# Placement of the last hidden-chunk transpose and the next pair's gathers among the expert down-projection matmuls

A Trainium2 kernel in raw Bass, reviewed for correctness before it was run.

## The reference

~~~python
import math
import jax, jax.numpy as jnp
from jax import lax
import numpy as np
D_MODEL = 1024
BATCH = 1
SEQ = 256
DEPTH = 2
CTX_LEN = 256
GRID_W = 64
W_FOURIER = D_MODEL // 2
N_FOURIER_GROUPS = 4
W_SSM = D_MODEL // 2
SSM_GROUP = 16
N_SSM_GROUPS = W_SSM // SSM_GROUP
SSM_STATE = 64
DT_MIN = 1e-3
DT_MAX = 1e-1
D_FF = ((8 * D_MODEL // 3 + 255) // 256) * 256
N_EXPERTS = 8
TOP_K = 2
D_FF_EXPERT = 7 * D_MODEL // 2
N_DENSE = (DEPTH + 1) // 2
N_MOE = DEPTH // 2
OFF_SSM = W_FOURIER
OFF_GA = W_FOURIER + W_SSM
OFF_GB = OFF_GA + D_MODEL
IN_COLS = OFF_GB + D_MODEL
EPS = 1e-6
POS_BASE = 10000.0
kernel_name = 'fourier_s5_gated_moe_diffusion_block'
def rmsnorm(x, g):
    xf = x.astype(jnp.float32)
    y = xf * lax.rsqrt(jnp.mean(xf * xf, axis=-1, keepdims=True) + EPS)
    return (y * g.astype(jnp.float32)).astype(x.dtype)
def sincos_2d(rows, dim, dtype):
    t = jnp.arange(rows * GRID_W)
    r = (t // GRID_W).astype(jnp.float32)
    col = (t % GRID_W).astype(jnp.float32)
    quarter = dim // 4
    omega = 1.0 / (POS_BASE ** (jnp.arange(quarter, dtype=jnp.float32) / quarter))
    ar = r[:, None] * omega
    ac = col[:, None] * omega
    return jnp.concatenate([jnp.sin(ar), jnp.cos(ar), jnp.sin(ac), jnp.cos(ac)], axis=-1).astype(dtype)
def adaln(cond, w_mod, b_mod):
    return jnp.split(jax.nn.silu(cond) @ w_mod + b_mod, 6, axis=-1)
def fourier_mix(u):
    b, n, _ = u.shape
    ug = u.reshape(b, n, N_FOURIER_GROUPS, W_FOURIER // N_FOURIER_GROUPS).astype(jnp.float32)
    y = jnp.fft.fft2(ug, axes=(1, 3), norm='ortho').real
    return y.reshape(b, n, W_FOURIER).astype(u.dtype)
def zoh_discretise(a_re, a_im, log_dt, b_re, b_im):
    lam = lax.complex(a_re.astype(jnp.float32), a_im.astype(jnp.float32))
    dt = jnp.exp(log_dt.astype(jnp.float32))[:, None]
    lam_dt = lam * dt
    lam_bar = jnp.exp(lam_dt)
    b_mat = lax.complex(b_re.astype(jnp.float32), b_im.astype(jnp.float32))
    b_bar = ((lam_bar - 1.0) / lam)[..., None] * b_mat
    return lam_dt, lam_bar, b_bar
def _scan_op(e1, e2):
    a1, b1 = e1
    a2, b2 = e2
    return a1 * a2, a2 * b1 + b2
def diag_scan(bu, lam_bar, lam_dt, h0):
    n = bu.shape[1]
    a = jnp.broadcast_to(lam_bar, bu.shape)
    _, h = lax.associative_scan(_scan_op, (a, bu), axis=1)
    if h0 is not None:
        steps = jnp.arange(1, n + 1, dtype=jnp.float32)[:, None, None]
        h = h + jnp.exp(lam_dt[None] * steps)[None] * h0[:, None]
    return h
def s5_branch(u_ctx, u_lat, a_re, a_im, log_dt, b_re, b_im, c_re, c_im, d_skip, need_ctx):
    dtype = u_lat.dtype
    def groups(u):
        return u.reshape(u.shape[0], u.shape[1], N_SSM_GROUPS, SSM_GROUP).astype(jnp.float32)
    uc = groups(u_ctx)
    ul = groups(u_lat)
    d = d_skip.astype(jnp.float32).reshape(N_SSM_GROUPS, SSM_GROUP)
    y_lat = d * ul
    y_ctx = d * uc
    for direction in range(2):
        rev = direction == 1
        flip = (lambda t: jnp.flip(t, axis=1)) if rev else (lambda t: t)
        lam_dt, lam_bar, b_bar = zoh_discretise(a_re[direction], a_im[direction], log_dt[direction],
                                                b_re[direction], b_im[direction])
        c_mat = lax.complex(c_re[direction].astype(jnp.float32), c_im[direction].astype(jnp.float32))
        bu_c = jnp.einsum('blgh,gph->blgp', flip(uc).astype(jnp.complex64), b_bar)
        h_c = diag_scan(bu_c, lam_bar, lam_dt, None)
        bu_l = jnp.einsum('blgh,gph->blgp', flip(ul).astype(jnp.complex64), b_bar)
        h_l = diag_scan(bu_l, lam_bar, lam_dt, h_c[:, -1])
        y_lat = y_lat + flip(jnp.einsum('blgp,ghp->blgh', h_l, c_mat).real)
        if need_ctx:
            y_ctx = y_ctx + flip(jnp.einsum('blgp,ghp->blgh', h_c, c_mat).real)
    def finish(y):
        return jax.nn.gelu(y).reshape(y.shape[0], y.shape[1], W_SSM).astype(dtype)
    return (finish(y_ctx) if need_ctx else None), finish(y_lat)
def merge_branches(p, y_s, w_four, w_glu_a, w_glu_b, w_out):
    g_a = jax.nn.sigmoid(p[..., OFF_GA:OFF_GB])
    g_b = jax.nn.sigmoid(p[..., OFF_GB:])
    y_a = fourier_mix(p[..., :OFF_SSM]) @ w_four
    y_b = (y_s @ w_glu_a) * jax.nn.sigmoid(y_s @ w_glu_b)
    return (g_a * y_a + g_b * y_b) @ w_out
def token_mixer(a_ctx, a_lat, w_in, w_four, a_re, a_im, log_dt, b_re, b_im, c_re, c_im,
                d_skip, w_glu_a, w_glu_b, w_out, need_ctx):
    p_lat = a_lat @ w_in
    if need_ctx:
        p_ctx = a_ctx @ w_in
        s_ctx = p_ctx[..., OFF_SSM:OFF_GA]
    else:
        p_ctx = None
        s_ctx = a_ctx @ w_in[:, OFF_SSM:OFF_GA]
    y_ctx, y_lat = s5_branch(s_ctx, p_lat[..., OFF_SSM:OFF_GA], a_re, a_im, log_dt,
                             b_re, b_im, c_re, c_im, d_skip, need_ctx)
    out_lat = merge_branches(p_lat, y_lat, w_four, w_glu_a, w_glu_b, w_out)
    out_ctx = merge_branches(p_ctx, y_ctx, w_four, w_glu_a, w_glu_b, w_out) if need_ctx else None
    return out_ctx, out_lat
def swiglu(t, w_gate, w_up, w_down):
    return (jax.nn.silu(t @ w_gate) * (t @ w_up)) @ w_down
def moe_swiglu(t, w_router, b_router, w_gate, w_up, w_down):
    b, n, d = t.shape
    tok = t.reshape(b * n, d)
    logits = (tok @ w_router).astype(jnp.float32) + b_router.astype(jnp.float32)
    top_v, top_i = lax.top_k(logits, TOP_K)
    top_w = jax.nn.softmax(top_v, axis=-1)
    combine = jnp.sum(jax.nn.one_hot(top_i, N_EXPERTS, dtype=jnp.float32) * top_w[..., None], axis=1)
    combine = combine.astype(tok.dtype)
    out = jnp.zeros_like(tok)
    for e in range(N_EXPERTS):
        out = out + combine[:, e:e + 1] * swiglu(tok, w_gate[e], w_up[e], w_down[e])
    return out.reshape(b, n, d)
def channel_mixer(l, t, ffn_w_gate, ffn_w_up, ffn_w_down,
                  moe_w_router, moe_b_router, moe_w_gate, moe_w_up, moe_w_down):
    i = l // 2
    if l % 2 == 0:
        return swiglu(t, ffn_w_gate[i], ffn_w_up[i], ffn_w_down[i])
    return moe_swiglu(t, moe_w_router[i], moe_b_router[i], moe_w_gate[i], moe_w_up[i], moe_w_down[i])
def setup_inputs(seed: int = 0) -> dict:
    key = jax.random.key(seed)
    ks = jax.random.split(key, 32)
    f32 = jnp.float32
    def nrm(k, shape, scale):
        return scale * jax.random.normal(k, shape, f32)
    G, P, H = N_SSM_GROUPS, SSM_STATE, SSM_GROUP
    a_im_init = math.pi * jnp.arange(P, dtype=f32)
    return {
        'x': nrm(ks[0], (BATCH, SEQ, D_MODEL), 1.0),
        'c': nrm(ks[1], (BATCH, D_MODEL), 1.0),
        'ctx': nrm(ks[2], (BATCH, CTX_LEN, D_MODEL), 1.0),
        'c_ctx': nrm(ks[3], (D_MODEL,), 1.0),
        'w_mod': nrm(ks[4], (DEPTH, D_MODEL, 6 * D_MODEL), 0.5 * D_MODEL ** -0.5),
        'b_mod': nrm(ks[5], (DEPTH, 6 * D_MODEL), 0.02),
        'norm1_g': 1.0 + nrm(ks[6], (DEPTH, D_MODEL), 0.02),
        'norm2_g': 1.0 + nrm(ks[7], (DEPTH, D_MODEL), 0.02),
        'w_in': nrm(ks[8], (DEPTH, D_MODEL, IN_COLS), D_MODEL ** -0.5),
        'w_four': nrm(ks[9], (DEPTH, W_FOURIER, D_MODEL), W_FOURIER ** -0.5),
        'ssm_a_re': -0.5 + nrm(ks[10], (DEPTH, 2, G, P), 0.01),
        'ssm_a_im': a_im_init + nrm(ks[11], (DEPTH, 2, G, P), 0.01),
        'ssm_log_dt': jax.random.uniform(ks[12], (DEPTH, 2, G), f32, math.log(DT_MIN), math.log(DT_MAX)),
        'ssm_b_re': nrm(ks[13], (DEPTH, 2, G, P, H), (2 * H) ** -0.5),
        'ssm_b_im': nrm(ks[14], (DEPTH, 2, G, P, H), (2 * H) ** -0.5),
        'ssm_c_re': nrm(ks[15], (DEPTH, 2, G, H, P), (2 * P) ** -0.5),
        'ssm_c_im': nrm(ks[16], (DEPTH, 2, G, H, P), (2 * P) ** -0.5),
        'ssm_d': nrm(ks[17], (DEPTH, W_SSM), 1.0),
        'w_glu_a': nrm(ks[18], (DEPTH, W_SSM, D_MODEL), W_SSM ** -0.5),
        'w_glu_b': nrm(ks[19], (DEPTH, W_SSM, D_MODEL), W_SSM ** -0.5),
        'w_out': nrm(ks[20], (DEPTH, D_MODEL, D_MODEL), D_MODEL ** -0.5),
        'ffn_w_gate': nrm(ks[21], (N_DENSE, D_MODEL, D_FF), D_MODEL ** -0.5),
        'ffn_w_up': nrm(ks[22], (N_DENSE, D_MODEL, D_FF), D_MODEL ** -0.5),
        'ffn_w_down': nrm(ks[23], (N_DENSE, D_FF, D_MODEL), D_FF ** -0.5),
        'moe_w_router': nrm(ks[24], (N_MOE, D_MODEL, N_EXPERTS), D_MODEL ** -0.5),
        'moe_b_router': nrm(ks[25], (N_MOE, N_EXPERTS), 0.01),
        'moe_w_gate': nrm(ks[26], (N_MOE, N_EXPERTS, D_MODEL, D_FF_EXPERT), D_MODEL ** -0.5),
        'moe_w_up': nrm(ks[27], (N_MOE, N_EXPERTS, D_MODEL, D_FF_EXPERT), D_MODEL ** -0.5),
        'moe_w_down': nrm(ks[28], (N_MOE, N_EXPERTS, D_FF_EXPERT, D_MODEL), D_FF_EXPERT ** -0.5),
        'final_g': 1.0 + nrm(ks[29], (D_MODEL,), 0.02),
    }
def reference(x, c, ctx, c_ctx, w_mod, b_mod, norm1_g, norm2_g, w_in, w_four,
              ssm_a_re, ssm_a_im, ssm_log_dt, ssm_b_re, ssm_b_im, ssm_c_re, ssm_c_im, ssm_d,
              w_glu_a, w_glu_b, w_out, ffn_w_gate, ffn_w_up, ffn_w_down,
              moe_w_router, moe_b_router, moe_w_gate, moe_w_up, moe_w_down, final_g):
    rows = x.shape[1] // GRID_W
    h = x + sincos_2d(rows, D_MODEL, x.dtype)[None]
    z = ctx
    for l in range(DEPTH):
        need_ctx = l < DEPTH - 1
        sh1, sc1, g1, sh2, sc2, g2 = [m[:, None, :] for m in adaln(c, w_mod[l], b_mod[l])]
        csh1, csc1, cg1, csh2, csc2, cg2 = adaln(c_ctx, w_mod[l], b_mod[l])
        a_lat = rmsnorm(h, norm1_g[l]) * (1.0 + sc1) + sh1
        a_ctx = rmsnorm(z, norm1_g[l]) * (1.0 + csc1) + csh1
        o_ctx, o_lat = token_mixer(a_ctx, a_lat, w_in[l], w_four[l],
                                   ssm_a_re[l], ssm_a_im[l], ssm_log_dt[l],
                                   ssm_b_re[l], ssm_b_im[l], ssm_c_re[l], ssm_c_im[l], ssm_d[l],
                                   w_glu_a[l], w_glu_b[l], w_out[l], need_ctx)
        h = h + g1 * o_lat
        f_lat = rmsnorm(h, norm2_g[l]) * (1.0 + sc2) + sh2
        h = h + g2 * channel_mixer(l, f_lat, ffn_w_gate, ffn_w_up, ffn_w_down,
                                   moe_w_router, moe_b_router, moe_w_gate, moe_w_up, moe_w_down)
        if need_ctx:
            z = z + cg1 * o_ctx
            f_ctx = rmsnorm(z, norm2_g[l]) * (1.0 + csc2) + csh2
            z = z + cg2 * channel_mixer(l, f_ctx, ffn_w_gate, ffn_w_up, ffn_w_down,
                                        moe_w_router, moe_b_router, moe_w_gate, moe_w_up, moe_w_down)
    return rmsnorm(h, final_g)
_drawn_inputs = setup_inputs
def setup_inputs(seed=0):
    import zlib
    import numpy as np
    out = dict(_drawn_inputs(seed))
    spreads = {}
    factors = {'ctx': 64.0,
     'c_ctx': 64.0,
     'norm1_g': 8.0,
     'norm2_g': 3.573,
     'ssm_a_re': 64.0,
     'ssm_a_im': 43.576,
     'ssm_log_dt': 46.744,
     'ssm_b_re': 46.864,
     'ssm_b_im': 42.56,
     'ssm_c_re': 59.64,
     'ssm_c_im': 46.112,
     'moe_b_router': 4.614,
     'final_g': 8.531}
    for name, (base, spread) in spreads.items():
        noise = np.random.default_rng([zlib.crc32(name.encode()), seed]).standard_normal(out[name].shape)
        drawn = base * np.exp(spread * noise) if base else spread * noise
        out[name] = __import__('jax').numpy.asarray(drawn.astype(out[name].dtype))
    for name, factor in factors.items():
        out[name] = (out[name] * factor).astype(out[name].dtype)
    return out
~~~

## The kernel before

This version passed the check below.

Parts that the change does not touch are left out, as marked.

~~~python
from contextlib import ExitStack
import numpy as np
import concourse.bass as bass
from concourse import mybir
F32 = mybir.dt.float32
F32R = mybir.dt.float32r
I32 = mybir.dt.int32
U32 = mybir.dt.uint32
ALU = mybir.AluOpType
ACT = mybir.ActivationFunctionType
AX = mybir.AxisListType
P = 128
D = 1024
KD = D // P
CTX = 256
SEQ = 256
NT = CTX + SEQ
DEPTH = 2
WF = 512
MB = WF // P
CHUNK = 8
NCH = NT // CHUNK
ST = 64
SG = 16
FF = 2816
FB = FF // P
PARTS = (12, 10)
NE = 8
FE = 3584
FCH = FE // 512
EPS = 1e-6
RING = 3
MRING = 3
SLOT = 4096
PLACES = KD // 2 * (SEQ // 64 + 64)
NLAG = 2 * CHUNK - 1
GW = NLAG * SG
ADA_TILES = 12 * DEPTH
MOD_BATCH = (4, 8, 12, ADA_TILES)
FFN_MOD = 12
MOD_TILE = (0, 1, 2, 3, 4, 5, 7, 10, 11, 12, 13, 14)
MOD_BEHIND = (1, 2, 3, 4, 5, 6, 7, 10, 12, 13, 14, 15)
PAIR_TILE = (2, 4, 6, 11, 13, 15)
ROWS_TILE = (4, 11, 15)
ITS = 2 * MB
NBP = 5
READ_BUF = ((3, 2, 0, 1, 3, 2, 0, 1), (4, 5, 0, 1, 4, 5, 0, 1))
TURNED = ((0, 1, 2, 4, 6), (3, 5, 7))
HALF_C = NCH // 2
C_ID, C_ONE, C_SEL, C_E16, C_MC = 0, 128, 256, 264, 280
C_FIRST = 282
C_TRI, C_IOTA, C_CS, C_CN, C_SN = 282, 410, 666, 922, 1434
C_N = 1946
# ... lines 54 to 83 left out
def program(nc, a, out, bps, cks, gds, uds, yds):
    top = ExitStack()
    with top:
        def sem(name):
            return top.enter_context(nc.semaphore(name))
        def sb(stack, name, shape, dt=F32):
            return stack.enter_context(nc.sbuf_tensor(name, shape, dt))
        ps = top.enter_context(nc.psum_tensor("ps", [P, 8, 512], F32))
# ... lines 92 to 207 left out
        for part, size in enumerate(PARTS):
            for m in range(part * PARTS[0], part * PARTS[0] + size):
                ffn_keys += [("gate", 0, m), ("up", 0, m)]
            ffn_keys += [("down" + str(part), 0, m) for m in range(8)]
        dense(ffn_keys[:4], (4, 5, 6, 7))
        dense(ffn_keys[4:], (0, 1, 4, 5))
# ... lines 214 to 260 left out
        SLOT_OF = {("w_in", 0, 0): 2, ("mod", 0, 6): 1, ("w_in", 0, 4): 1, ("mod", 0, 7): 0, ("w_in", 0, 5): 0,
# ... lines 262 to 264 left out
        FFN_SLOT = (0, 2, 1)
# ... lines 266 to 271 left out
        moves = stream
        stream = [k for k in stream if k[0] not in ("pack", "toep", "ys")]
        stream_at = {k: i for i, k in enumerate(stream)}
        slot_at, use_at, before_at = [], [], []
        first = stream_at[ffn_tiles[0]]
        for i, key in enumerate(stream):
            if i < first:
                slot = SLOT_OF.get(key, i % RING)
            elif key[0] == "mod":
                slot = FFN_SLOT[2]
            elif key in ffn_tiles[0:15]:
                slot = FFN_SLOT[ffn_tiles.index(key) % 2]
            else:
# ... lines 285 to 291 left out
        for l in range(DEPTH):
# ... lines 293 to 302 left out
            for n in range(4):
                for part in range(2):
                    last_use[("ffn_down" + str(part), l, n)] = ("down" + str(part), l, 2 * n + 1)
        moe_order = [("gate", 0), ("up", 0)]
        for c in range(1, FCH):
            moe_order += [("gate", c), ("up", c), ("down", c - 1)]
        moe_order += [("down", FCH - 1)]
        moe_at = {k: i for i, k in enumerate(moe_order)}
        def tile_src(key):
# ... lines 312 to 353 left out
        G = sb(mix, "G", [P, KD, NT])
# ... lines 355 to 360 left out
        OW = sb(out0_high, "OW", [P, 2, SLOT], F32R)
# ... lines 362 to 378 left out
        GR = sb(mix, "GR", [P, 2 * SLOT])
        G2 = GR[:, 0:SLOT].rearrange("p (k t) -> p k t", k=KD)
        R3 = GR[:, SLOT:2 * SLOT]
        Q = R3.rearrange("p (a m c) -> p a m c", a=4, m=4)
# ... lines 383 to 405 left out
        H = sb(mix, "H", [P, NCH + 1, 2, 32])
# ... lines 407 to 414 left out
        BLOCKS = [("ga", 0, m) for m in range(2, 8)] + [("f", 0, m) for m in range(4)] + [("gb", 0, m) for m in range(8)]
        BLOCK_HIGH = [GA0] + [GAs[i % 4] for i in range(9)] + [GH0, GH1, GH2, GH1, GH4, GH5, GH4, GH5]
        GATES = BLOCKS.index(("gb", 0, 0))
# ... lines 418 to 434 left out
        FOUR_HIGH = [aTh0[:, 4 + m, :] for m in range(4)] + [FHs[m][:] for m in range(4)]
# ... lines 436 to 445 left out
        SQ = sb(squares, "SQ", [P, KD, NT])
# ... lines 447 to 454 left out
        FWH = [sb(ffn, "FWH0", [P, SLOT], F32R), FWH1]
# ... lines 456 to 465 left out
        WH = [sb(moe, f"WH{i}", [P, SLOT], F32R) for i in range(2)]
        WL = [sb(moe, f"WL{i}", [P, SLOT], F32R) for i in range(2)]
# ... lines 468 to 480 left out
        S = sb(moe, "S", [P, 2, 2 * P], F32R)
# ... lines 482 to 527 left out
        MISC = len(misc_order)
        FIRST = 5
        FTOK_BANK = (0, 1, 2, 4)
        TILES = len(moe_order)
        HALF = SLOT // 2
        first_pass = [("before", 0, "G", g) for g in range(4)] + [("before", 0, "W", 0)]
        for i_ in range(NE // 2):
            first_pass += [(i_,) + m_ for m_ in misc_order
                           if (i_, m_[0], m_[1]) != (0, 0, "S") and not ((i_, m_[0]) == (NE // 2 - 1, 1) and m_[1] in "WG")]
        highs0 = [m_ for m_ in first_pass if m_[2] in "TG"]
        highs = [m_ for m_ in misc_order if m_[1] in "TG"]
        def misc_use(pas, i, what, par=0):
            if pas == 0:
                u, x = first_pass.index((i, par) + what), 0
            elif isinstance(i, str):
                u, x = len(first_pass) + [("G", 0), ("G", 1), ("G", 2), ("G", 3), ("W", 0)].index(what), 0
            else:
# ... lines 545 to 552 left out
        def pairs_of(eng, pas, body):
# ... lines 554 to 556 left out
            else:
                with eng.Fori(0, NE // 2) as i:
                    body(i)
        def at_end(pas, i, par):
            return pas == 0 and (i, par) == (NE // 2 - 1, 1)
        @block.sync
        def _(sp):
            sp.dma_start(silu_c[:], a["cT"]).then_inc(cond_in, 16)
            sp.dma_start(con[:, 0:C_FIRST], a["con"][:, 0:C_FIRST]).then_inc(con_in, 16)
            def ring_load(key):
# ... lines 567 to 580 left out
                if key[0] == "ck":
                    for b in range(6):
                        sp.wait_ge(cw_stored[b], reads_stored(key[1], 4 * key[2] + 3, b))
                if before_at[n] is not None:
                    before = stream[before_at[n]]
                    if before[0] == "mod" and before[2] >= FFN_MOD:
                        sp.wait_ge(mod_step, 2 * KD * (before[2] - FFN_MOD + 1))
                    elif before[0] == "mod":
                        sp.wait_ge(mod_rows_done, before[2] + 1)
                    else:
# ... lines 591 to 620 left out
            for key in moves:
                if key[0] == "pack":
                    pack_load(key[1])
                elif key[0] == "toep":
                    toep_load(key[1])
                elif key[0] == "ys":
                    ys_move(key[1], key[2])
                else:
# ... lines 629 to 638 left out
            def expert(e, pas):
                x = e + NE * pas
                for t in range(MRING, TILES + MRING):
# ... lines 642 to 644 left out
                    if t < TILES:
                        load(t, e, x)
                    elif pas == 0:
                        load(t - TILES, e + 1, x + 1)
                    else:
# ... lines 650 to 666 left out
        def _(act):
# ... lines 668 to 705 left out
            def turned(l, n):
                mh, q = n // 4, n % 4
                b = 0 if n in TURNED[0] else 1
                BW = (BWs, BW1)[b]
# ... lines 710 to 1009 left out
            def pair(pas, i):
                for par in range(2):
# ... lines 1012 to 1017 left out
                    for t, (kind, c) in enumerate(moe_order):
                        if (kind, c) == ("down", 6) and at_end(pas, i, par):
                            continue
                        act.wait_ge(tile_done, x * TILES + t + 1)
                        if kind == "gate":
# ... lines 1023 to 1026 left out
                            if c >= 1:
                                take_high(pas, i, ("T", c - 1), hTh[:, (c - 1) % 2].rearrange("p a c -> p (a c)"), par)
                        if (kind, c) == ("up", 5) and not at_end(pas, i, par):
                            take_weights(pas, i, par, 1 - par)
                        if (kind, c) == ("up", 6):
                            if par and not at_end(pas, i, par):
                                for g in range(2):
                                    take_high(pas, i, ("G", g), xg_high(g), par)
# ... lines 1035 to 1037 left out
                            continue
                        if (kind, c, par) == ("down", 5, 1) and not at_end(pas, i, par):
                            for g in range(2, 4):
                                take_high(pas, i, ("G", g), xg_high(g), par)
                        if (kind, c) == ("down", 6) and not pas:
                            for h in range(2):
                                outputs_high(h, par)
                        if t + 2 < TILES or not at_end(pas, i, par):
                            split(t + 2, (par + t) % 2, x)
            begin(0)
# ... lines 1048 to 1066 left out
        def _(dve):
            V = nc.vector
# ... lines 1069 to 1081 left out
            BIG = 12582912.0
# ... lines 1083 to 1277 left out
            def mod_add(i, blocks):
                if i not in MOD_TILE:
                    return
                t = FFN_MOD + MOD_TILE.index(i)
# ... lines 1282 to 1413 left out
            for l in range(DEPTH):
# ... lines 1415 to 1459 left out
                UN = 8
# ... lines 1461 to 1551 left out
                if l == 0:
# ... lines 1553 to 1557 left out
                    for part, size in enumerate(PARTS):
# ... lines 1559 to 1572 left out
                        for m in range(8):
                            residual(("down" + str(part), l, m), l, m, 40, 0, part == 1)
                            if m % 2 == 0:
                                weights_low(tile + 1)
# ... lines 1577 to 1669 left out
            def pair(pas, i):
                for par in range(2):
# ... lines 1672 to 1678 left out
                    for t, (kind, c) in enumerate(moe_order):
                        if kind == "gate" and c >= 1:
                            take_low(pas, i, ("T", c - 1), ht(hTh, c - 1), ht(hTl, c - 1), par)
                        if (kind, c) == ("gate", 0) and not head:
                            for j in range(2):
                                scatter(pas, i, j, par)
                        if kind == "up":
# ... lines 1686 to 1689 left out
                            V.tensor_tensor(hd[:, c % 2, :], gs[:, c % 2, :], ps[:, 2 * (c % 2) + 1, :],
                                            ALU.mult).then_inc(hid_ready, 1)
                        if (kind, c) == ("up", 0) and not head:
                            for j in range(2, 4):
                                scatter(pas, i, j, par)
                        if (kind, c) == ("up", 1) and par and not at_end(pas, i, par):
                            onehot(pas, e + 1)
                            token_weights(e + 1)
                        if (kind, c) == ("up", 6):
                            if par and not at_end(pas, i, par):
                                for g in range(2):
                                    take_low(pas, i, ("G", g), xg(XGh, g), xg(XGl, g), par)
# ... lines 1702 to 1704 left out
                            continue
                        if (kind, c, par) == ("down", 5, 1) and not at_end(pas, i, par):
                            for g in range(2, 4):
                                take_low(pas, i, ("G", g), xg(XGh, g), xg(XGl, g), par)
                        if (kind, c) == ("down", 6) and not pas and not at_end(pas, i, par):
                            for h in range(2):
                                dve.wait_ge(ye_ready, x * 2 + h + 1)
                                outputs_low(h, par)
                        if t + 2 < TILES or not at_end(pas, i, par):
                            split(t + 2, (par + t) % 2, x)
            begin(0)
# ... lines 1716 to 1738 left out
        def _(pe):
# ... lines 1740 to 1810 left out
            def split_product(key, wh, wl, xh, xl, n, m0, tile):
                bank = bank_for(pe, key)
                for k in range(n):
                    if m0 is not None:
                        pe.wait_ge(hid_high, m0 + k + 1)
                    mm(bank, wh[:, k, :], xh(k), start=(k == 0), stop=False)
                for k in range(n):
                    if m0 is not None:
                        pe.wait_ge(hid_low, m0 + k + 1)
                    mm(bank, wh[:, k, :], xl[:, k, :], start=False, stop=False)
# ... lines 1821 to 1985 left out
            def first_hidden():
                wh, wl = (v.rearrange("p (u k c) -> p u k c", u=2, k=KD)
                          for v in (FWH[0][:], ringl[slot_at[stream_at[ffn_tiles[0]]]][:]))
                outs = [(bank_for(pe, (n_u, 0, m)), u, m) for m in range(2) for u, n_u in enumerate(("gate", "up"))]
                for k in range(KD):
                    pe.wait_ge(a_high, k + 1)
                    for bank, u, m in outs:
                        mm(bank, wh[:, u, k, P * m:P * m + P], aTh[:, k, :], start=(k == 0), stop=False)
                pe.wait_ge(w_low, 1)
                for k in range(KD):
                    for bank, u, m in outs:
                        mm(bank, wl[:, u, k, P * m:P * m + P], aTh[:, k, :], start=False, stop=False)
                for k in range(KD):
                    pe.wait_ge(a_ready, KD + k + 1)
                    for bank, u, m in outs:
                        last = mm(bank, wh[:, u, k, P * m:P * m + P], aTl[:, k, :], start=False, stop=(k == KD - 1))
                        if k == KD - 1:
                            last.then_inc(dense_done, 1)
            for l in range(DEPTH):
# ... lines 2005 to 2148 left out
                    if l == 0 and m in (0, 1, 2, 3, 5, 7):
                        turn(1, {0: 2, 1: 3, 2: 4, 3: 5, 5: 6, 7: 7}[m])
                if l == 0:
                    mod_sums(10)
                for name in ("glub", "glua"):
                    w = slot(("w_" + name[:3] + "_" + name[3], l, 0))[:].rearrange("p (k c) -> p k c", k=MB)
                    pe.wait_ge(ys_in, 16 * 2 * (l + 1))
                    for m in range(8):
                        product((name, l, m), [(w[:, k, P * m:P * m + P], pack[:, k, 0:CHUNK * n]) for k in range(MB)], n_)
                        if l == 0 and name == "glub" and m >= 2:
                            lags(1, m - 2)
                        if l == 0 and name == "glua" and m < 2:
                            lags(1, 6 + m)
                        if l == 0 and name == "glub" and m == 0:
                            mod_turn(10)
                    if l == 0 and name == "glub":
                        mod_sums(11)
                if l == 0:
                    mod_turn(11)
                if l:
                    split_outputs()
                if l == 0:
                    split_mixed()
                sums(l, 1)
                if l == 0:
                    idle_bank = bank_for(pe, ("gate", 0, 1))
                else:
                    taken(pe, ("out", 1, 5))
                    idle_bank = ps[:, 5, :]
                keep_on(idle_bank, 3)
                inverse_rows(l, 1)
                keep_on(idle_bank, 2 if l else 4)
                if l == 0:
                    for i_, (name, _, t) in enumerate(ffn_tiles):
                        pe.wait_ge(w_high, i_ + 1)
                        part = int(name[-1]) if name[-1] in "01" else None
                        w_ = tile_src(ffn_tiles[i_]).shape[-1]
                        low = ringl[slot_at[stream_at[ffn_tiles[i_]]]][:, 0:w_]
                        if i_ == 0:
                            first_hidden()
                        elif part is None:
                            wh, wl = (v.rearrange("p (u k c) -> p u k c", u=2, k=KD) for v in (FWH[i_ % 2][:], low))
                            for m in range(2):
                                for u, n_u in enumerate(("gate", "up")):
                                    split_product((n_u, l, 2 * t + m), wh[:, u, :, P * m:P * m + P],
                                                  wl[:, u, :, P * m:P * m + P], lambda k: aTh[:, k, :], aTl, KD, None, i_ + 1)
                                if m == 0 and i_ in PAIR_TILE:
                                    mod_pair(FFN_MOD + 2 * PAIR_TILE.index(i_) + 1)
                        else:
                            wh, wl = (v.rearrange("p (k c) -> p k c", k=PARTS[part])
                                      for v in (FWH[i_ % 2][:, 0:w_], low))
                            for m in range(2):
                                split_product((name[4:], l, 2 * t + m), wh[:, :, P * m:P * m + P],
                                              wl[:, :, P * m:P * m + P], hidh, hidl, PARTS[part],
                                              part * PARTS[0] if t + m == 0 else None, i_ + 1)
                                if m == 0 and i_ in PAIR_TILE:
                                    mod_pair(FFN_MOD + 2 * PAIR_TILE.index(i_) + 1)
                        if i_ - 1 in ROWS_TILE:
                            mod_turn(FFN_MOD + 4 * ROWS_TILE.index(i_ - 1) + 3)
            for k in range(KD):
                pe.wait_ge(a_ready, (2 * DEPTH - 1) * KD + k + 1)
                for t in range(2):
                    last = mm(ps[:, 7 - t, 0:NE], aT[:, k, CTX + P * t:CTX + P * t + P], wrt[:, k, :],
                              start=(k == 0), stop=(k == KD - 1))
                if k == KD - 1:
                    last.then_inc(logits_done, 1)
                for t in range(2):
                    last = nc.tensor.transpose(ps[:, FTOK_BANK[2 * t + k // 4], P * (k % 4):P * (k % 4) + P],
                                               aT[:, k, CTX + P * t:CTX + P * t + P], ident)
                    if k % 4 == 3:
                        last.then_inc(ftok_done, 1)
            keep_on(idle_bank, 5)
            pe.wait_ge(sel_ready, 1)
            tri = con[:, C_TRI:C_TRI + P]
            mm(ps[:, 7, 16:24], tri, sel[:, 0, :], start=True, stop=True)
            mm(ps[:, 7, 24:32], ones, sel[:, 0, :], start=True, stop=False)
            mm(ps[:, 7, 24:32], tri, sel[:, 1, :], start=False, stop=True)
            mm(ps[:, 7, 32:40], ones, sel[:, 0, :], start=True, stop=False)
            mm(ps[:, 7, 32:40], ones, sel[:, 1, :], start=False, stop=True).then_inc(rank_done, 1)
            keep_on(idle_bank, 3)
            pe.wait_ge(ftok_low, 2)
            def misc(pas, i, what, par=0):
                b, n, _ = misc_use(pas, i, what, par)
                if not (pas == 0 and i == "before" and what in (("G", 0), ("G", 1))):
                    pe.wait_ge(misc_taken[b], n)
                return ps[:, 6 + b, :]
            def gather(pas, i, g, par=0):
                bank = misc(pas, i, ("G", g), par)
                for k in range(2):
                    o = P * (2 * g + k)
                    for n, (f, t) in enumerate(((ftokh, 0), (ftokl, 0), (ftokh, 1), (ftokl, 1))):
                        last = mm(bank[:, 2 * P * k:2 * P * k + 2 * P], f[:, t, o:o + P], S[:, t, :],
                                  start=(n == 0), stop=(n == 3))
                last.then_inc(misc_done, 1)
            def turn_weights(pas, i, par, of):
                bank = misc(pas, i, ("W", 0), par)
                for t in range(2):
                    nc.tensor.transpose(bank[:, P * t:P * t + P], S[:, t, P * of:P * of + P].bitcast(F32), ident)
                for t in range(2):
                    last = mm(bank[:, SEQ:SEQ + 1], S[:, t, P * of:P * of + P].bitcast(F32), wtok[:, t, of:of + 1],
                              start=(t == 0), stop=(t == 1))
                last.then_inc(misc_done, 1)
            def turn_hidden(pas, i, x, c, par):
                bank = misc(pas, i, ("T", c), par)
                pe.wait_ge(hid_ready, x * FCH + c + 1)
                for j in range(4):
                    last = nc.tensor.transpose(bank[:, P * j:P * j + P], hd[:, c % 2, P * j:P * j + P], ident)
                last.then_inc(misc_done, 1)
            def scatter(pas, i, j, par, of):
                bank = misc(pas, i, ("S", j), par)
                for i_ in range(2):
                    m = 2 * j + i_
                    for y, part in enumerate((yeh, yel)):
                        last = mm(bank[:, 256 * i_:256 * i_ + 256], part[:, P * m:P * m + P], SelT[:, of, :],
                                  start=(y == 0), stop=(y == 1))
                last.then_inc(misc_done, 1)
            def begin(pas):
                pe.wait_ge(onehot_ready, NE // 2 * pas + 1)
                for g in range(4):
                    if g == 2:
                        pe.wait_ge(ftok_low, 4)
                    gather(pas, "before", g)
                pe.wait_ge(wtok_ready, NE // 2 * pas + 1)
                turn_weights(pas, "before", 0, 0)
            def gathered(pas, i, par):
                for g in range(2, 4):
                    b, n, _ = misc_use(pas, i, ("G", g), par)
                    pe.wait_ge(misc_taken[b], n + 1)
            def last_outputs(outs, wh, wl, high):
                pe.wait_ge(high_done, high + 2)
                for h, (out_, pairs, _, _) in enumerate(outs):
                    for (ah, al), o in pairs:
                        mm(out_, ah, wh[:, o:o + 512], start=False, stop=False)
                        mm(out_, al, wh[:, o:o + 512], start=False, stop=False)
                    pe.wait_ge(low_done, high + 2)
                    for q, ((ah, _), o) in enumerate(pairs):
                        last = mm(out_, ah, wl[:, o:o + 512], start=False, stop=(q == len(pairs) - 1))
                    last.then_inc(first_half if h == 0 else tile_done, 1)
            def pair(pas, i):
                for par in range(2):
                    e = i * 2 + par
                    x = e + NE * pas
                    head = pas == 0 and (i, par) == (0, 0)
                    for t, (kind, c) in enumerate(moe_order):
                        buf = (par + t) % 2
                        high = x * (2 * TILES) + 2 * t
                        if kind == "down":
                            outs = [(ps[:, 4 + h, :],
                                     [((hTh[:, c % 2, j, :], hTl[:, c % 2, j, :]), D * j + 512 * h)
                                      for j in range(4)], c == 0, c == FCH - 1) for h in range(2)]
                            b, n, _ = misc_use(pas, i, ("T", c), par)
                            pe.wait_ge(misc_taken[b], n + 1)
                        else:
                            outs = [(ps[:, 2 * (c % 2) + (kind == "up"), :],
                                     [((XGh[:, k, P * par:P * par + P], XGl[:, k, P * par:P * par + P]), 512 * k)
                                      for k in range(KD)], True, True)]
                            if kind == "gate" and c >= 2:
                                pe.wait_ge(hid_ready, x * FCH + c - 1)
                        if at_end(pas, i, par) and (kind, c) == ("down", 6):
                            last_outputs(outs, WH[buf], WL[buf], high)
                            continue
                        seen = 0
                        for out_, pairs, first, final in outs:
                            for q, ((ah, al), o) in enumerate(pairs):
                                half = 1 if kind == "down" and q < 2 else 2 if kind == "down" else 1 + (q >= 4)
                                if half > seen:
                                    pe.wait_ge(high_done, high + half)
                                    seen = half
                                mm(out_, ah, WH[buf][:, o:o + 512], start=(first and q == 0), stop=False)
                                mm(out_, al, WH[buf][:, o:o + 512], start=False, stop=False)
                            if (kind, c, seen) == ("down", 5, 2) and out_ is outs[0][0]:
                                turn_hidden(pas, i, x, 6, par)
                            elif (kind, c, par) == ("down", 5, 1) and not at_end(pas, i, par):
                                for g in range(2, 4):
                                    gather(pas, i, g, par)
                        seen = 0
                        for out_, pairs, first, final in outs:
                            for q, ((ah, al), o) in enumerate(pairs):
                                half = 1 if kind == "down" and q < 2 else 2 if kind == "down" else 1 + (q >= 4)
                                if half > seen:
                                    pe.wait_ge(low_done, high + half)
                                    seen = half
                                last = mm(out_, ah, WL[buf][:, o:o + 512], start=False,
                                          stop=(final and q == len(pairs) - 1))
                        last.then_inc(tile_done, 1)
                        if kind == "gate":
                            if c == 0:
                                if not head:
                                    pe.wait_ge(ye_low, x * 2)
                                    for j in range(2):
                                        scatter(pas, i, j, par, 1 - par)
                            else:
                                turn_hidden(pas, i, x, c - 1, par)
                        if (kind, c) == ("up", 0) and not head:
                            for j in range(2, 4):
                                scatter(pas, i, j, par, 1 - par)
                        if (kind, c) == ("up", 5) and not at_end(pas, i, par):
                            if par:
                                pe.wait_ge(wtok_ready, i + (NE // 2 * pas + 2))
                            turn_weights(pas, i, par, 1 - par)
                        if (kind, c) == ("up", 6):
                            if par and not at_end(pas, i, par):
                                for g in range(2):
                                    gather(pas, i, g, par)
                if not at_end(pas, i, 1):
                    gathered(pas, i, 1)
            begin(0)
            pe.wait_ge(count_ready, 1)
            most = pe.value_load(cnti[0:1, 0:1], min_val=0, max_val=SEQ)
            gathered(0, "before", 0)
            pairs_of(pe, 0, lambda i: pair(0, i))
            with pe.If(most > P):
                begin(1)
                gathered(1, "before", 0)
                pairs_of(pe, 1, lambda i: pair(1, i))
                pe.wait_ge(ye_low, 4 * NE)
            for j in range(4):
                pe.wait_ge(ye_low, 2 * NE - 1 + j // 2)
                for i_ in range(2):
                    m = 2 * j + i_
                    for y, part in enumerate((yeh, yel)):
                        last = mm(ps[:, j, 256 * i_:256 * i_ + 256], part[:, P * m:P * m + P], SelT[:, 1, :],
                                  start=(y == 0), stop=(y == 1))
                last.then_inc(last_done, 1)
            for k in range(KD):
                pe.wait_ge(last_squared, k + 1)
                for g in range(2):
                    last = mm(ps[32 * g:32 * g + 32, 4, 0:P], ones[:, 0:32], fin[:, k, P * g:P * g + P],
                              start=(k == 0), stop=(k == KD - 1))
            last.then_inc(last_sums, 1)
            pe.wait_ge(last_inverse, 1)
            for g in range(2):
                last = mm(ps[:, 5, P * g:P * g + P], ident[0:ST, 32 * g:32 * g + 1].to_broadcast([ST, P]),
                          rms[0:ST, 0:P], start=True, stop=True)
            last.then_inc(last_spread, 1)
def layout(x, c, ctx, c_ctx, w_mod, b_mod, norm1_g, norm2_g, w_in, w_four, ssm_a_re, ssm_a_im, ssm_log_dt,
           ssm_b_re, ssm_b_im, ssm_c_re, ssm_c_im, ssm_d, w_glu_a, w_glu_b, w_out, ffn_w_gate, ffn_w_up,
           ffn_w_down, moe_w_router, moe_b_router, moe_w_gate, moe_w_up, moe_w_down, final_g):
    def cut(w, rows, cols):
        lead = w.shape[:-2]
        k, n = w.shape[-2:]
        w = w.reshape(*lead, k // P, P, n // cols, cols)
        nl = len(lead)
        w = w.transpose(*range(nl), nl + 2, nl + 1, nl, nl + 3)
        return w.reshape(*lead, n // cols, P, (k // P) * cols)
    def vec(v):
        v = v.reshape(*v.shape[:-1], v.shape[-1] // P, P)
        return np.moveaxis(v, -1, 0)
    r = {"con": constants(), "pos": positions()}
    tok = np.concatenate([ctx[0], x[0]], axis=0)
    r["xT"] = tok.T.reshape(KD, P, NT).transpose(1, 0, 2)
    r["cT"] = np.stack([vec(c_ctx), vec(c[0])], axis=-1)
    r["w_mod"] = cut(w_mod, D, 512).reshape(ADA_TILES, P, SLOT)
    r["bmod"] = vec(b_mod)
    r["gains"] = vec(np.stack([norm1_g[0], norm2_g[0], norm1_g[1], norm2_g[1], final_g]))
    r["w_in"] = cut(w_in, D, 512)
    r["w_out"] = cut(w_out, D, 512)
    for n, w in (("w_four", w_four), ("w_glu_a", w_glu_a), ("w_glu_b", w_glu_b)):
        r[n] = cut(w, WF, D)[:, 0]
    def states(v):
        v = v.reshape(DEPTH, 2, MB, 4, 2, ST, -1).transpose(4, 5, 0, 2, 1, 3, 6)
        return v.reshape(P, DEPTH, 32, -1)
    def both(re, im):
        return np.stack([states(re), states(im)], axis=2)
    r["lam"] = np.stack([states(ssm_a_re), states(ssm_a_im)], axis=1).reshape(P, 2, 2 * 32)
    r["ldt"] = states(np.broadcast_to(ssm_log_dt[..., None], ssm_a_re.shape)).reshape(P, 2 * 32)
    cr, ci = (v.swapaxes(-1, -2) for v in (ssm_c_re, ssm_c_im))
    r["bc"] = np.stack([both(ssm_b_re, ssm_b_im), both(cr, ci)], axis=2)\
        .transpose(1, 0, 2, 3, 4, 5).reshape(DEPTH, P, 2 * 2 * 32 * SG)
    r["dskip"] = vec(ssm_d)
    g = cut(ffn_w_gate[0], D, 256)
    u = cut(ffn_w_up[0], D, 256)
    r["ffn_gu"] = np.concatenate([g, u], axis=-1)
    r["ffn_down0"] = cut(ffn_w_down[0, :PARTS[0] * P], PARTS[0] * P, 256)
    r["ffn_down1"] = cut(ffn_w_down[0, PARTS[0] * P:], PARTS[1] * P, 256)
    r["wrt"] = moe_w_router[0].reshape(KD, P, NE).transpose(1, 0, 2)
    r["brt"] = np.broadcast_to(moe_b_router[0], (P, NE))
    r["moe_gate"] = cut(moe_w_gate[0], D, 512).reshape(NE * FCH, P, SLOT)
    r["moe_up"] = cut(moe_w_up[0], D, 512).reshape(NE * FCH, P, SLOT)
    r["moe_down"] = moe_w_down[0].reshape(NE, FCH, 4, P, D).transpose(0, 1, 3, 2, 4).reshape(NE * FCH, P, SLOT)
    return {k: np.ascontiguousarray(v) for k, v in r.items()}
def declare(nc, arrays):
    a = {k: nc.dram_tensor("in_" + k, v.shape, F32, kind="ExternalInput").ap() for k, v in arrays.items()}
    out = nc.dram_tensor("out", (P, KD, SEQ), F32, kind="ExternalOutput").ap()
    bps = nc.dram_tensor("bps", (2, P, SLOT), F32, kind="Internal").ap()
    cks = nc.dram_tensor("cks", (2 * DEPTH, P, SLOT), F32, kind="Internal").ap()
    gds = nc.dram_tensor("gds", (DEPTH, MB, P, GW), F32, kind="Internal").ap()
    uds = nc.dram_tensor("uds", (DEPTH, MB, P, NT), F32, kind="Internal").ap()
    yds = nc.dram_tensor("yds", (DEPTH, MB, P, NT), F32, kind="Internal").ap()
    program(nc, a, out, bps, cks, gds, uds, yds)
def kernel(**inputs):
    import concourse.bacc as bacc
    from concourse.bass_utils import run_bass_kernel_spmd
    arrays = layout(**{k: np.asarray(v) for k, v in inputs.items()})
    nc = bacc.Bacc("TRN2", target_bir_lowering=False, num_devices=1, dynamic_dma_scratch_size=128)
    declare(nc, arrays)
    r = run_bass_kernel_spmd(nc, [{"in_" + k: v for k, v in arrays.items()}], core_ids=[0])
    y = r.results[0]["out"]
    return np.ascontiguousarray(y.transpose(1, 0, 2).reshape(D, SEQ).T)[None]
~~~

## The change

In the `("down", 5)` tile of each expert, TensorE also transposes hidden chunk 6 and, on the odd expert of a pair, gathers tokens for the next pair. The change moves `turn_hidden(pas, i, x, 6, par)` from the end of the first output half to just after the second matmul pair of the second half. PE then has more matmuls to run before it waits on `hid_ready` and on the misc bank. The gathers of groups 2 and 3 are meant to follow as before.

~~~diff
--- before.py
+++ after.py
@@ -2315,11 +2315,11 @@
                                     pe.wait_ge(high_done, high + half)
                                     seen = half
                                 mm(out_, ah, WH[buf][:, o:o + 512], start=(first and q == 0), stop=False)
                                 mm(out_, al, WH[buf][:, o:o + 512], start=False, stop=False)
-                            if (kind, c, seen) == ("down", 5, 2) and out_ is outs[0][0]:
-                                turn_hidden(pas, i, x, 6, par)
-                            elif (kind, c, par) == ("down", 5, 1) and not at_end(pas, i, par):
+                                if (kind, c, q) == ("down", 5, 1) and out_ is outs[1][0]:
+                                    turn_hidden(pas, i, x, 6, par)
+                            if (kind, c, par) == ("down", 5, 1) and not at_end(pas, i, par):
                                 for g in range(2, 4):
                                     gather(pas, i, g, par)
                         seen = 0
                         for out_, pairs, first, final in outs:
~~~

## The check

The check is the build for the chip, then a run in the instruction-level simulator with its race detector on. The run must end, and the outputs must be finite and agree with the reference within bounds. The ways it can end:

A. it passes
B. a data race: two accesses to the same memory (SBUF, PSUM or DRAM) that nothing orders, a PSUM bank conflict among them
C. a semaphore race: a wait that different increments can meet, or an increment or clear that is not ordered with a wait and can change what the wait sees
D. deadlock or hang: instructions wait on each other for ever, whether the build finds the cycle, the simulator stops, or the run times out
E. NaN or inf turns up in an output or on the way
F. wrong values: finite, but they differ from the reference by more than the check allows
G. a read of memory that was never written or still holds another tile's data, or an access out of bounds
H. the build refuses the kernel: no space, an operand or instruction that the hardware rules do not allow, or a check of the builder such as low-precision accumulation
I. the chip stops the program with an error

## The review, before the run

**Control flow of the edited branch (least trusted).** In the old code, `if (kind, c, seen) == ("down", 5, 2) and out_ is outs[0][0]` consumed the `outs[0]` iteration. The `elif` with the gathers could therefore run only for `outs[1]`.

The new code tests `if (kind, c, par) == ("down", 5, 1) and not at_end(...)` at the end of every `outs` iteration, with no condition on `out_`. For par = 1 and i = 0, 1, 2 the gathers run twice, and the first run comes before `turn_hidden(6)`.

- Old PE order: T6, G2, G3.
- New PE order: G2, G3, T6, G2, G3.

**Counts.** Each of these calls ends in `last.then_inc(misc_done, 1)`. Let C be the value of `misc_done` after G1 at `("up", 6)`. Consumers on ACT and DVE take their numbers from `misc_use`, which the diff leaves alone: T6 at C+1, G2 at C+2, G3 at C+3, next S0 at C+4. The end of `misc_use` and the bodies of the take functions are not shown. The alternation of banks 6 and 7 and the index-based waits are inferred from `ps[:, 6 + b, :]` and `first_pass.index`.

**Trace at i = 0, par = 1.**
- G2 waits only for G1 to be taken, writes its bank and raises `misc_done` to C+1.
- The T6 consumers accept that value. They copy T6's bank, which still holds G0's gathered tokens, into `hTh[:, 0]` and `hTl[:, 0]`. G0 wrote all 512 columns, so the data are finite but wrong.
- Their `misc_taken` increment releases G3, which shares T6's bank. No hang follows here.
- The real T6 then overwrites that bank, followed by the second G2 and G3. `misc_done` ends at C+5 instead of C+3.
- ACT takes G2 and G3 only after `act.wait_ge(tile_done, x * TILES + t + 1)` for down 5. That comes after the second gathers in PE order, so those reads are ordered and get the right data.
- The T6 slot is lost, so `down 6` for this expert multiplies token data.

**Next pair, i = 1, par = 0.** The scatter consumer on DVE at `("gate", 0)` needs C+4 for S0, and `misc_done` already stands at C+5. DVE may read S0's bank before or while PE's `scatter(pas, i, j, par, 1 - par)` writes it.

The PE write waits only for the previous `misc_taken` of that bank (G2's), so nothing orders it after the DVE read either. This is an unordered PE write and DVE read of one PSUM bank. The Trainium skill's page on PSUM calls two engines on one bank and quadrant at once a collision that the hardware does not arbitrate. Later misc uses keep the two-count lead, which grows by two per pair up to i = 2. The race detector should report this before outputs are compared.

**Checked and safe.**
- par = 0: no gather runs. T6 moves within the tile but stays next in the misc order, so counts match.
- At the end (i = 3, par = 1): `not at_end` blocks the gathers, T6 is issued once, and PE waits for its take before `last_outputs`.
- `out_ is outs[1][0]` with q = 1 is true exactly once per down 5 tile.
- Transposes inside the open accumulation of bank 5 go to banks 6 and 7, so they do not touch its zero region.
- `hid_ready` at `x * FCH + 7` is raised by DVE after up 6 and needs nothing from down 5.
- `hd[:, 0]` is next overwritten after the following expert's up 0, past T6 in PE order.
- `high_done`, `low_done` and `tile_done` counts are unchanged.
- There are no new shapes, dtypes or allocations, so a build refusal is unlikely.

**Deadlock.** The one new suspicious wait is G3's wait for T6's take before T6 exists. G2's increment satisfies the T6 consumers. The old code also issued G3 inside down 5 after T6, so the T6 take cannot depend on down 5's `tile_done`.

**Numerics.** If the detector missed the overlap, the lost hidden chunk would still give wrong finite values.

Chances: A 2%, B 77%, C 5%, D 5%, E 1%, F 8%, G 1%, H 0%, I 1%.

Forecast: B

## The result

The version failed with a data race.

~~~text
PsumBankConflict: PSUM bank conflict (core 0): DVE READ(ps) and the earlier PE WRITE(ps) both use PSUM bank 7, partitions 0-31, and nothing orders them: the earlier instruction is PE instruction #5481 and engine DVE is only synchronized with PE instructions through #5453. Two engines may not access one 2048-byte PSUM bank within the same 32-partition quadrant at the same time, reads included and whether or not their bytes overlap (here partitions 0-127 on PE and 0-127 on DVE): the bank is one single-ported RAM per partition and the hardware does not arbitrate. On trn2 the NEFF runs to completion and NRT reports TRAINIUM_NC_ERROR_TYPE_PSUM_COLLISION (NRT_EXEC_COMPLETED_WITH_ERR, code 1004), a colliding read can return corrupted data and a colliding Activation or DVE write is mostly dropped; measured for every pairing of a PE write, an Activation read or write and a DVE read or write in one block, clean across quadrants and across banks. Order the two with a semaphore wait, or put them on different banks. (neuron-cc's scheduler fences such pairs, in a pass concourse does not run; Tile serializes the accesses to each PSUM bank.)
Prior Instruction I-14674 :  PE Matmult out=[dt.float32@ps_set+3840:[[4096, 128], [1, 256]]] in=[dt.float32r@SelT_set+256:[[512, 128], [1, 256]], dt.float32r@yel_set+128:[[1024, 128], [1, 128]]] start_tensor_calc=False stop_tensor_calc=True tile_size=(128, 128) tile_position=(0, 0)  update:S[misc_done]++1
Current Instruction I-6195 : DVE TensorScalarPtr wait:S[misc_done]>=30 out=[dt.float32@hT_set+256:[[4096, 128], [1, 256]]] in=[dt.float32@ps_set+3584:[[4096, 128], [1, 256]], dt.float32@modv_set+177:[[192, 128], [1, 1]], dt.float32@hT_set+256:[[4096, 128], [1, 256]]] op0=AluOpType.mult reverse0=False op1=AluOpType.add reverse1=False apply_transpose=False is_tensor_scalar_addr=False is_scalar_tensor_tensor=True is_tensor_tensor_scan=False negate_second_output=False 
~~~

## The repair

A later version passed the same check. Against the failing version:

~~~diff
--- before.py
+++ after.py
@@ -2312,19 +2312,19 @@
                             for q, ((ah, al), o) in enumerate(pairs):
                                 half = 1 if kind == "down" and q < 2 else 2 if kind == "down" else 1 + (q >= 4)
                                 if half > seen:
                                     pe.wait_ge(high_done, high + half)
                                     seen = half
                                 mm(out_, ah, WH[buf][:, o:o + 512], start=(first and q == 0), stop=False)
                                 mm(out_, al, WH[buf][:, o:o + 512], start=False, stop=False)
                                 if (kind, c, q) == ("down", 5, 1) and out_ is outs[1][0]:
                                     turn_hidden(pas, i, x, 6, par)
-                            if (kind, c, par) == ("down", 5, 1) and not at_end(pas, i, par):
+                            if (kind, c, par) == ("down", 5, 1) and not at_end(pas, i, par) and out_ is outs[1][0]:
                                 for g in range(2, 4):
                                     gather(pas, i, g, par)
                         seen = 0
                         for out_, pairs, first, final in outs:
                             for q, ((ah, al), o) in enumerate(pairs):
                                 half = 1 if kind == "down" and q < 2 else 2 if kind == "down" else 1 + (q >= 4)
                                 if half > seen:
                                     pe.wait_ge(low_done, high + half)
                                     seen = half
~~~

## Why

**The fault.** The old branch was an `if` on `out_ is outs[0][0]` followed by an `elif` for the gathers. The first arm used up the `outs[0]` iteration, so the `elif` fired only for `outs[1]`. The change moved `turn_hidden` into the inner loop and turned the second arm into `if (kind, c, par) == ("down", 5, 1) and not at_end(pas, i, par):`, with no condition on `out_`. It stands inside `for out_, pairs, first, final in outs:`, so it now runs once per output half. For par = 1 and i = 0, 1, 2 of pass 0, PE issues G2, G3, T6, G2, G3 instead of T6, G2, G3.

**The counts.** Every misc use on PE ends in one `last.then_inc(misc_done, 1)`.
- `begin(0)` makes 5 uses: four gathers and one weight turn.
- Pair 0, par 0 makes 8: T0 to T6 and W, with no scatters because `head` is true. The total is 13.
- Pair 0, par 1 makes 13 up to G1: S0 to S3, T0 to T5, W, G0 and G1. The total is 26.

In the intended order T6 is 27, G2 is 28, G3 is 29, and S0 of pair 1 (i = 1, par = 0) is 30. In the failing version the first G2 is 27, the first G3 28, T6 29, the second G2 30 and the second G3 31. S0 would raise the count to 32.

**The message.** The DVE instruction carries `wait:S[misc_done]>=30` and reads `ps_set+3584`, which is bank 7 at column 0. It adds into `hT_set+256`, so it is the scatter consumer for S0, m = 0. The PE instruction writes `ps_set+3840` from `yel_set+128` and `SelT_set+256`. That is the last matmul of a `scatter` with j = 0, i_ = 1 and `of` = 1, hence par = 0: S0 itself. Being the 30th intended use, it falls on bank 7 if the banks alternate, as the message bears out.

The second G2 already met the value 30. DVE's wait therefore proves nothing about S0, and DVE may read bank 7 while PE writes it. PE's own waits before S0 do not help. `misc_taken` concerns the bank's previous use, and `pe.wait_ge(ye_low, x * 2)` concerns the preceding expert's outputs. Neither follows DVE's scatter read.

The sync gap agrees. 5481 − 5453 = 28, which is 24 matmuls of gate 0 plus 4 of S0 if only matmuls are numbered. On that numbering, DVE was ordered through the end of down 6 and no further.

**The repair.** The added `and out_ is outs[1][0]` makes the gathers run once, at the end of the second half, after `turn_hidden`. The order is again T6, G2, G3, and 30 can be met only by S0's last matmul. This cures the cause, because the producer count matches the consumer numbers again. The moved `turn_hidden` stays in the passing version, so the move itself is not at fault.

**Not settled.** By the same counts, the consumers of T6 at 27 would be released by the first G2. They would copy what G0 left in the bank, and down 6 would then multiply the wrong data. The run stopped at the conflict, so no wrong value was shown (not run).

## On a chip

Yes. The Trainium skill's page on PSUM says the hardware does not arbitrate two engines on one bank and quadrant at the same time: the run then ends with status 1004 and a colliding read can return wrong data. By the code's counts, even without an overlap in time DVE may take bank 7 before S0 is written, and T6's consumers are released by the wrong increment; neither was run on a chip.

## The review in hindsight

The review was right. The deciding step was reading the lost `elif` as a lost condition: "The new code tests ... at the end of every `outs` iteration, with no condition on `out_`." It then carried the doubled increments forward to "DVE at `("gate", 0)` needs C+4 for S0, and `misc_done` already stands at C+5". With C = 26 that is the 30 in the message, and the engines, the operation and the trip all match.

Two steps were looser. "The PE write waits only for the previous `misc_taken` of that bank" overlooks `pe.wait_ge(ye_low, x * 2)` just before `scatter(pas, i, j, par, 1 - par)`. The conclusion holds, because that count concerns the previous expert's outputs, before DVE's scatter read. The claim that the reads of G2 and G3 are ordered rests on ACT's `tile_done` wait alone. DVE also calls `take_low` for these groups, and that side was not closed.

## What to carry to other kernels

When one arm of an `if`/`elif` is moved elsewhere, write down what the other arm inherited from its failure; here the `elif` had silently limited a block to one loop iteration. If the block raises a counting semaphore, count its increments per trip again and compare them with the consumers' fixed wait values. A surplus increment need not fail where it is made: here it supplied the value for a wait in the next pair, before the PSUM write that the wait was meant to follow.
